# A change to a kernel

A Trainium2 kernel in Tile. Each change is traced through the code before it is run; then its result is given, and at the end why.

## The inputs

From the reference program:

~~~python
D_MODEL = 1024
BATCH = 1
SEQ = 2048
DEPTH = 1
D_MIX = D_MODEL
HEAD_DIM = 64
ATT_WIDTH = D_MIX // 2
N_Q_HEADS = ATT_WIDTH // HEAD_DIM
N_KV_HEADS = 2
Q_WIDTH = N_Q_HEADS * HEAD_DIM
KV_WIDTH = N_KV_HEADS * HEAD_DIM
HY_WIDTH = D_MIX - ATT_WIDTH
HY_ORDER = 2
IN_PROJ_WIDTH = Q_WIDTH + 2 * KV_WIDTH + (HY_ORDER + 1) * HY_WIDTH
D_FF = 4 * D_MODEL
GRID_W = 64
Q_BLOCK = 128
ROPE_THETA = 10000.0
SHORT_CONV = 3
FILTER_EMB = 33
FILTER_HIDDEN = 64
N_DIRS = 2
N_FILT = HY_ORDER * N_DIRS * HY_WIDTH
SHORT_DECAY_PCT = 0.3
LONG_DECAY_PCT = 1.5
DECAY_TARGET = 1e-2
EPS = 1e-6
kernel_name = 'hymba_attn_hyena_encoder'
~~~

## The kernel

This version passes the check below. Parts that the changes do not touch are left out, as marked.

~~~python
import math
from contextlib import ExitStack
from itertools import chain, islice
import numpy as np
import concourse.bass as bass
import concourse.tile as tile
from concourse import mybir
from concourse.masks import make_identity
F32 = mybir.dt.float32
F32R = mybir.dt.float32r
I32 = mybir.dt.int32
AF = mybir.ActivationFunctionType
ALU = mybir.AluOpType
AX = mybir.AxisListType
PSUM = bass.MemoryType.PSUM
DRAM = bass.MemoryType.DRAM
P = 128
SEQ = 2048
DM = 1024
NT = SEQ // P
ND = DM // P
HD = 64
NQ = 8
NKV = 2
G = NQ // NKV
QW = NQ * HD
HYW = 512
DFF = 4096
EPS = 1e-6
RSQRT_BITS = float(0x5F3759DF)
def f32(ap):
    return ap.bitcast(F32)
class Ctx:
    pass
def setup(tc, ctx, a):
    nc = tc.nc
    k = Ctx()
    k.nc, k.tc, k.a = nc, tc, a
    k.cpool = ctx.enter_context(tc.tile_pool(name="cpool", bufs=1))
    k.dram = ctx.enter_context(tc.tile_pool(name="dram", bufs=1, space=DRAM))
    k.ident = k.cpool.tile([P, P], F32, name="ident")
# ... lines 42 to 56 stand in the diff
    k.h2_d = k.dram.tile([SEQ, DM], F32, name="h2_d")
    k.mo_d = k.dram.tile([7, P, 4, 512], F32, name="mo_d")
    k.H_d = k.dram.tile([2, DFF // 512, 4, P, 2, 2, 2, P], F32, name="H_d")
    k.u_d = k.dram.tile([3 * HYW, SEQ], F32, name="u_d")
# ... lines 61 to 67 stand in the diff
        self.double = dict(double)
        assert sum(self.bufs.values()) + sum(self.double.values()) <= 8
        self.cm = k.tc.tile_pool(name=name, bufs=1, space=PSUM, reuse_waits="tile")
    def __enter__(self):
        self.pool = self.cm.__enter__()
        return self
    def __exit__(self, *e):
        return self.cm.__exit__(*e)
# ... lines 76 to 106 stand in the diff
        if i % n == n - 1:
            yield
def mixed(a, na, b, nb):
    while True:
        for gen, n, other in ((a, na, b), (b, nb, a)):
            for _ in range(n):
                if next(gen, "done") == "done":
# ... lines 114 to 119 stand in the diff
            return
def mm3(k, out, l_hi, l_lo, r_hi, r_lo, start, stop):
    mm = k.nc.tensor.matmul
    mm(out, l_hi, r_hi, start=start, stop=False)
    mm(out, l_hi, r_lo, start=False, stop=False)
    mm(out, l_lo, r_hi, start=False, stop=stop)
XL, FL = 1, 3
def qkv_proj(k, pa, ps, side):
    nc, a = k.nc, k.a
    x, w_in = a["x"][0], a["w_in"][0]
    k.g1 = k.cpool.tile([P, ND], F32, name="g1")
# ... lines 131 to 142 left out
    def load_w(c0, c1):
        for d in range(ND):
            raw = pa.tile([P, c1 - c0], F32, name=f"wraw{c0}", bufs=2)
            nc.sync.dma_start(out=raw[:], in_=w_in[d * P:(d + 1) * P, c0:c1])
            nc.scalar.mul(out=wh[:, d, c0:c1], in_=raw[:], mul=k.g1[:, d:d + 1])
            nc.vector.scalar_tensor_tensor(out=wl[:, d, c0:c1], in0=raw[:], scalar=k.g1[:, d:d + 1],
                                           in1=f32(wh[:, d, c0:c1]), op0=ALU.mult, op1=ALU.subtract)
    def load_x(t):
        xt = pa.tile([P, DM], F32, name="xt", bufs=2)
        nc.sync.dma_start(out=xt[:], in_=x[t * P:(t + 1) * P, :])
        return xt
    def normed(t, xt):
# ... lines 155 to 161 stand in the diff
        hi = pa.tile([P, ND, P], F32R, name="ah", bufs=2)
        lo = pa.tile([P, ND, P], F32R, name="al", bufs=2)
        for d0 in range(0, ND, 4):
            tp = ps.get("tp", "tp")
            for d in range(4):
                nc.tensor.transpose(tp[:, d * P:(d + 1) * P], xs[:, (d0 + d) * P:(d0 + d + 1) * P], k.ident[:])
# ... lines 168 to 170 left out
        for i, part in enumerate((hi, lo)):
            nc.sync.dma_start(out=k.aT_d[i, :, t * P:(t + 1) * P].rearrange("(d p) t -> p d t", p=P), in_=f32(part[:]))
        return hi, lo
    def project(hi, lo, c0, cw):
        o = ps.get("qk", "qkv")
        for d in range(ND):
            mm3(k, o[:, :cw], hi[:, d], lo[:, d], wh[:, d, c0:c0 + cw], wl[:, d, c0:c0 + cw], d == 0, d == ND - 1)
        return o
    NH = NQ + NKV
    def taken(t, oq, okv):
        y = pa.tile([P, NH, HD], F32, name="y", bufs=2)
        nc.scalar.copy(out=y[:, :NQ], in_=oq[:].rearrange("p (h e) -> p h e", e=HD))
        nc.scalar.copy(out=y[:, NQ:], in_=okv[:, :P].rearrange("p (h e) -> p h e", e=HD))
        vhl = pa.tile([P, NKV, 2, HD], F32R, name="vhl")
        vv = okv[:, P:2 * P].rearrange("p (h e) -> p h e", e=HD)
        nc.scalar.copy(out=vhl[:, :, 0], in_=vv)
# ... lines 187 to 191 left out
        cs = pa.tile([P, 2, HD], F32, name="cs", bufs=2)
        nc.sync.dma_start(out=cs[:], in_=a["rope"][t * P:(t + 1) * P])
        for i, s in enumerate((slice(0, NQ), slice(NQ, NH))):
            n = s.stop - s.start
            nc.gpsimd.tensor_mul(out=y[:, s], in0=y[:, s], in1=qkg[:, i:i + 1].to_broadcast([P, n, HD]))
        w = pa.tile([P, NH, HD], F32, name="w", bufs=2)
        nc.gpsimd.tensor_mul(out=w[:], in0=y[:], in1=cs[:, 0:1].to_broadcast([P, NH, HD]))
        return y, z, w, cs
# ... lines 200 to 206 stand in the diff
        for ax in range(2):
            for b in range(2):
                nc.vector.tensor_mul(out=zv[:, :, ax, b], in0=yv[:, :, ax, 1 - b],
                                     in1=sv[:, ax, b].unsqueeze(1).to_broadcast([P, NH, 16]))
# ... lines 211 to 213 left out
        nc.scalar.copy(out=hl[:, :, 0], in_=w[:])
# ... lines 215 to 223 left out
        tp = ps.get("tq", "tq", F32R)
# ... lines 225 to 228 left out
        nc.scalar.copy(out=qs[:], in_=f32(tp[:]).rearrange("p (h t) -> p h t", t=P))
        ts = slice(t * P, (t + 1) * P)
# ... lines 231 to 291 left out
        c0 = 768 + ct * P
        raw = pu.tile([P, ND, P], F32, name="uraw", bufs=2)
        nc.sync.dma_start(out=raw[:], in_=w_in[:, c0:c0 + P].rearrange("(d p) c -> p d c", p=P))
        def split():
            for d in range(ND):
                nc.scalar.mul(out=w[:, 0, d], in_=raw[:, d], mul=k.g1[:, d:d + 1])
                nc.gpsimd.tensor_mul(out=raw[:, d], in0=raw[:, d], in1=k.g1[:, d:d + 1].to_broadcast([P, P]))
                nc.gpsimd.tensor_sub(out=w[:, 1, d], in0=raw[:, d], in1=f32(w[:, 0, d]))
                yield
            nc.sync.dma_start(out=k.uw_d[ct], in_=f32(w[:]))
            yield
# ... lines 303 to 305 left out
    for _ in rest:
# ... lines 307 to 309 left out
        for ct in range(nct):
# ... lines 311 to 346 left out
    for part in range(2):
# ... lines 348 to 355 left out
    src = k.q_d[kv * G:(kv + 1) * G, :, t * P:(t + 1) * P].rearrange("h p t -> p h t")
# ... lines 357 to 366 left out
    fold = a1.tile([P, HD], F32, name="fold", bufs=1)
# ... lines 368 to 371 left out
    ones = a1.tile([P, P], F32R, name="ones", bufs=1)
# ... lines 373 to 389 left out
        nc.scalar.copy(out=u.q2[HD:], in_=s[HD:].rearrange("p (h t) -> p h t", t=P))
# ... lines 391 to 393 left out
        hi, lo = kt[u.kv, b]
# ... lines 395 to 400 left out
        nc.scalar.copy(out=ph[:], in_=p[:])
# ... lines 402 to 424 left out
        nc.vector.reciprocal(out=r[:], in_=f[:, 256:256 + G])
# ... lines 426 to 444 left out
    units, hold = [], []
    total = NKV * NT * 16
# ... lines 447 to 482 left out
NOP = 8
NRAW = 4
def mix_weights(k, pool, part):
    nc, a = k.nc, k.a
    wo, raws = [], []
    for c in range(4):
        r0 = (4 * part + c) * P
        raw = pool.tile([P, DM], F32, name="oraw", tag="raw", bufs=NRAW)
        (nc.scalar if part else nc.sync).dma_start(out=raw[:], in_=a["w_out"][0, r0:r0 + P, :])
        raws.append(raw)
    yield
    for c, raw in enumerate(raws):
        g = k.go[:, 4 * part + c:4 * part + c + 1]
        hi, lo = (k.wa.tile([P, DM], F32R, name="wo", tag="op", bufs=NOP) for _ in range(2))
        nc.scalar.mul(out=hi[:], in_=raw[:], mul=g)
# ... lines 498 to 504 stand in the diff
    nc.scalar.dma_start(out=k.go[:, 0:4], in_=a["attn_out_g"][0].rearrange("(c p) -> p c", p=P),
# ... lines 506 to 532 stand in the diff
    nc.sync.dma_start(out=hx[:], in_=k.z_d[1][:, t * P:(t + 1) * P].rearrange("(c p) t -> p c t", p=P))
    sq = k.wa.tile([P, 4, P], F32, name="sq")
# ... lines 535 to 541 stand in the diff
    d = ps.get("s", "op")
    js = slice(j * 512, (j + 1) * 512)
    for c in range(4):
        mm3(k, d[:], hi[:, c], lo[:, c], wo[c][0][:, js], wo[c][1][:, js], c == 0, c == 3)
        yield
# ... lines 547 to 560 stand in the diff
USES = 1, 2, 6, 7, 5, 3, 4
def products(n):
    return [(i - back, p) for i in range(n + 1) for p, back in CYCLE if 0 <= i - back < n]
def left_sums(engine, s1, s2, s3, s4, a11, a12, a21, a22):
    engine.tensor_add(out=s1, in0=a21, in1=a22)
    engine.tensor_sub(out=s2, in0=s1, in1=a11)
    engine.tensor_sub(out=s3, in0=a11, in1=a21)
    engine.tensor_sub(out=s4, in0=a12, in1=s2)
def right_sums(engine, t1, t2, t3, b11, b12, b22):
    engine.tensor_sub(out=t1, in0=b12, in1=b11)
    engine.tensor_sub(out=t2, in0=b22, in1=t1)
    engine.tensor_sub(out=t3, in0=b22, in1=b12)
M_SLOT = {1: 0, 2: 1, 3: 3, 4: 6, 5: 4, 6: 5, 7: 2}
def mix(k, mo, pool, ps, side, mlp):
    nc, a = k.nc, k.a
    g2 = pool.tile([P, ND], F32, name="g2", bufs=1)
    nc.scalar.dma_start(out=g2[:], in_=a["norm2_g"][0].rearrange("(d p) -> p d", p=P), allow_slow_non_contiguous=True)
    k.mh, k.ml = ([mo.tile([P, 4, 512], F32R, name=f"m{part}{i}", bufs=1) for i in range(7)] for part in "hl")
    order = [(half, i, s) for half in range(2) for i in range(4) for s in range(2)]
    tiles = [8 * half + 4 * s + i for half, i, s in order]
    weights = mix_weights(k, mo, 1)
# ... lines 582 to 588 stand in the diff
        nc.scalar.activation(out=m[:], in_=h[:], func=AF.Square, accum_out=ssq[:])
        r2 = rstd_from_root(k, pool, ssq[:], DM, 1, "r2")
        nc.vector.tensor_scalar_mul(out=m[:], in0=h[:], scalar1=r2[:])
# ... lines 592 to 624 left out
        cur = hx
# ... lines 626 to 646 left out
    raws, sums, ops, blk = {}, {}, {}, {}
    k.mi = None
    def load(n):
        raws[n] = []
        for i in range(2):
            raw = mo.tile([P, ND, P], F32, name="w1raw", tag="raw", bufs=NRAW)
            f0 = n % (NB // 2) * 256 + i * P
            nc.sync.dma_start(out=raw[:], in_=a["w_mlp_in"][0, :, f0:f0 + P].rearrange("(d p) f -> p d f", p=P))
            raws[n].append(raw)
# ... lines 656 to 667 left out
        nc.scalar.copy(out=op[:, 0], in_=sums[n][p])
        nc.vector.tensor_sub(out=op[:, 1], in0=sums[n][p], in1=f32(op[:, 0]))
        ops[n, p] = op
# ... lines 671 to 675 left out
        nc.scalar.copy(out=k.mh[j][:], in_=f32(k.ml[j][:]))
        nc.vector.tensor_sub(out=k.ml[j][:], in0=f32(k.ml[j][:]), in1=f32(k.mh[j][:]))
    def tile(name, bufs):
        return k.mi.tile([P, 512], F32, name=name, bufs=bufs)
    def add(x, u, name="r", bufs=4):
# ... lines 681 to 689 left out
        half, f = n // (NB // 2), n % (NB // 2)
# ... lines 691 to 694 left out
    def product(n, p):
        op, j, g = ops.pop((n, p)), M_SLOT[p], bank(p)
        for c in range(4):
            mm3(k, g, op[:, 0, c], op[:, 1, c], k.mh[j][:, c], k.ml[j][:, c], c == 0, c == 3)
        return g
# ... lines 700 to 718 left out
            b.p1 = tile("sn", 2)
# ... lines 720 to 742 left out
        half, q, i = n // (NQD * 4), n // 4 % NQD, n % 4
# ... lines 744 to 747 left out
        hi = pool.tile([P, 2, 2, 2, P], F32R, name="hh", bufs=4)
        if n == 0:
            final_tiles()
        lo = pool.tile([P, 2, 2, 2, P], F32R, name="hl", bufs=4)
        hops[n] = hi, lo
        nc.scalar.copy(out=hi[:], in_=st[:])
# ... lines 754 to 757 left out
        outs.append(pool.tile([P, DM], F32, name="o", bufs=2))
# ... lines 759 to 761 left out
        src = a["w_mlp_out"][0, f0:f0 + 256].rearrange("(k p) n -> p k n", p=P)
# ... lines 763 to 768 left out
        raw = wraw.pop((q, c))
# ... lines 770 to 785 left out
        ssq = pool.tile([P, 1], F32, name="fs", bufs=2)
# ... lines 787 to 805 left out
        half, q, i = n // (NQD * 4), n // 4, n % 4
# ... lines 807 to 817 left out
        hi, lo = hops.pop(n)
# ... lines 819 to 840 left out
    n = pool.tile([P, 512], F32, name="sn", bufs=2)
# ... lines 842 to 878 left out
    args = []
# ... lines 880 to 885 left out
    args = []
# ... lines 887 to 891 left out
        args = []
# ... lines 893 to 901 left out
def filter_taps(k, f1, ps):
# ... lines 903 to 909 left out
        nc.scalar.copy(out=w4h[:, c], in_=w4[:])
        nc.vector.tensor_sub(out=w4l[:, c], in0=w4[:], in1=f32(w4h[:, c]))
    dl = f1.tile([P, 16], F32, name="dl")
    nc.sync.dma_start(out=dl[:], in_=a["filt_deltas"][0].rearrange("(c p) -> p c", p=P),
                      allow_slow_non_contiguous=True)
    dn = f1.tile([P, 16], F32, name="dn")
# ... lines 916 to 921 stand in the diff
            tr = f1.tile([P, 512], F32, name="tr", bufs=2)
            nc.sync.dma_start(out=tr[:], in_=a["trow"][i:i + 1, s].to_broadcast([P, 512]))
            for o in range(2):
                for ct in range(4):
                    ci = o * 8 + i * 4 + ct
                    cs = slice(ct * P, (ct + 1) * P)
                    ex = f1.tile([P, 512], F32, name="ex", bufs=2)
                    nc.scalar.activation(out=ex[:], in_=tr[:], func=AF.Exp, scale=dn[:, ci:ci + 1])
                    d = ps.get("u", "ft")
                    for part, w in enumerate((w4h, w4l)):
                        nc.tensor.matmul(d[:], w[:, o * 2 + i, cs], k.hc[:, i, s], start=part == 0, stop=part == 1)
                    tp = f1.tile([P, 512], F32, name="taps", bufs=3)
# ... lines 934 to 1107 stand in the diff
        bl = c1.tile([P, 2, 512], F32R, name="bl", tag="al", bufs=AB)
        for half in range(2):
            tp = ps.get("s", "bt")
            for g in range(4):
                nc.tensor.transpose(tp[:, g * P:(g + 1) * P], A[:, (4 * gb + g) * 2 + half], k.ident[:])
            nc.scalar.copy(out=bh[:, half], in_=tp[:])
# ... lines 1114 to 1132 stand in the diff
    return p, q
def filter_features():
    f = np.float32
    t = np.linspace(0.0, 1.0, SEQ, dtype=f)
    bands = 16
    w = (f(2.0 * math.pi) * np.arange(SEQ, dtype=f) / f(SEQ)).astype(f)
    ang = (w[:, None] * np.linspace(1e-4, bands - 1, bands, dtype=f)[None, :]).astype(f)
    z = np.concatenate([t[:, None], np.cos(ang), -np.sin(ang)], axis=-1).astype(f)
    p, q = filter_positions()
    return (np.ascontiguousarray(np.concatenate([z[p].T, z[q].T], axis=0)),
            np.ascontiguousarray(np.stack([t[p], t[q]])))
def packed(n1, k1ri):
# ... lines 1145 to 1151 stand in the diff
    for c in range(32):
        ang, im, k1 = packed(n1, c)
        fwd[:, c] = -np.sin(ang) if im else np.cos(ang)
        inv[c, :] = (-np.sin(ang) if im else np.cos(ang)) * ((1.0 if k1 in (0, 16) else 2.0) / 4096.0)
    taps = np.zeros((4, 32, 32, 4))
    for c in range(4):
        taps[c, :, :, c] = fwd
# ... lines 1159 to 1176 stand in the diff
    half = HD // 2
    inv = np.float32(10000.0) ** (-np.arange(0, half, 2, dtype=np.float32) / np.float32(half))
    inv = inv.astype(np.float32)
    t = np.zeros((SEQ, 2, HD), np.float32)
    for i, pos in enumerate((row, col)):
        ang = (pos[:, None] * inv[None, :]).astype(np.float32)
        c, s = np.cos(ang), np.sin(ang)
        o = 32 * i
        t[:, 0, o:o + 16] = c
        t[:, 0, o + 16:o + 32] = c
        t[:, 1, o:o + 16] = -s
        t[:, 1, o + 16:o + 32] = s
# ... lines 1189 to 1196 stand in the diff
def encoder_layer(tc, a):
    with ExitStack() as ctx:
        k = setup(tc, ctx, a)
        with sbuf(k, "hid") as hid, sbuf(k, "early") as k.early:
            k.hc = hid.tile([P, 2, SEQ], F32R, name="hc")
# ... lines 1202 to 1220 stand in the diff
                        mix(k, mo, mx, ps, side, mlp)
                    with sbuf(k, "mi") as k.mi:
                        pump(mlp)
        with sbuf(k, "out") as out, Banks(k, "ps5", {}, {"x": 4}) as ps:
# ... lines 1225 to 1240 left out
~~~

## The check

Each version is built for the chip and then run in the instruction-level simulator with its race detector on. The run must end, and the outputs must be finite and agree with the reference within bounds. A version can fail by a data race, a semaphore race, a deadlock, NaN or inf, wrong values, a read of memory that it has not written, or a refusal by the build. The simulator fills memory that was never written with NaN and refuses most reads of bytes that still belong to an earlier tile. Tile gives a tile its slot at its first write; tiles of one tag take their slots in the order in which the code first writes them, while other ready work may be reordered; a deadlock over slots is found when the kernel is built.

## Change 1, to the kernel above

~~~diff
--- before.py
+++ after.py
@@ -42,15 +42,16 @@
     make_identity(nc, k.ident)
     k.identr = k.cpool.tile([P, P], F32R, name="identr")
     nc.vector.tensor_copy(out=k.identr[:], in_=k.ident[:])
+    k.norm = k.cpool.tile([P, 4], F32, name="norm")
     k.q_d = k.dram.tile([NQ, P, SEQ], F32, name="q_d")
     k.k_d = k.dram.tile([NKV, 2, P, SEQ], F32, name="k_d")
     k.v_d = k.dram.tile([NT, P, NKV, P], F32, name="v_d")
     k.aT_d = k.dram.tile([2, DM, SEQ], F32, name="aT_d")
     k.att_d = k.dram.tile([SEQ, QW], F32, name="att_d")
-    k.tw_d = k.dram.tile([2, 17, P, 2, 3, P], F32, name="tw_d")
+    k.tw_d = k.dram.tile([2, 17, P, 2, 2, P], F32, name="tw_d")
+    k.d4_d = k.dram.tile([2, P, 2, 2, P], F32, name="d4_d")
     k.h_d = k.dram.tile([SEQ, DM], F32, name="h_d")
     k.taps_d = k.dram.tile([2, HYW, 2 * SEQ], F32, name="taps_d")
-    k.nrm_d = k.dram.tile([2, HYW], F32, name="nrm_d")
     k.F_d = k.dram.tile([2, 17, P, 2, HYW], F32, name="F_d")
     k.z_d = [k.dram.tile([HYW, SEQ], F32, name=f"z_d{i}") for i in range(2)]
     k.uw_d = k.dram.tile([3 * HYW // P, P, 2, ND, P], F32, name="uw_d")
@@ -61,7 +62,6 @@
     return k
 def sbuf(k, name, bufs=1, **kw):
     return k.tc.tile_pool(name=name, bufs=bufs, reuse_waits="tile", **kw)
-RS = lambda *a: rstd_from_root(*a)
 class Banks:
     def __init__(self, k, name, single, double=()):
         self.bufs = {**dict(single), **dict(double)}
@@ -76,31 +76,24 @@
     def get(self, tag, name, dtype=F32):
         shape = [P, 2, 512] if tag in self.double else [P, 512]
         return self.pool.tile(shape, dtype, name=name, tag=tag, bufs=self.bufs[tag])
-def rstd_of(k, pool, ssq, n, width, name):
+def rstd_steps(k, pool, ssq, n, width, name, got):
     nc = k.nc
     y = pool.tile([P, width], F32, name=name + "y")
-    r = pool.tile([P, width], F32, name=name)
+    r = pool.tile([P, width], F32, name=name, bufs=2)
     e = pool.tile([P, width], F32, name=name + "e")
     nc.vector.tensor_scalar(out=y[:], in0=ssq, scalar1=1.0 / n, scalar2=EPS, op0=ALU.mult, op1=ALU.add)
-    nc.vector.tensor_scalar(out=r[:].bitcast(I32), in0=y[:].bitcast(I32), scalar1=-0.5, scalar2=RSQRT_BITS,
-                            op0=ALU.mult, op1=ALU.add)
-    for _ in range(3):
-        nc.vector.tensor_mul(out=e[:], in0=r[:], in1=r[:])
-        nc.vector.scalar_tensor_tensor(out=e[:], in0=e[:], scalar=-0.5, in1=y[:], op0=ALU.mult, op1=ALU.mult)
-        nc.vector.scalar_tensor_tensor(out=r[:], in0=e[:], scalar=1.5, in1=r[:], op0=ALU.add, op1=ALU.mult)
-    return r
-def rstd_from_root(k, pool, ssq, n, width, name):
-    nc = k.nc
-    y = pool.tile([P, width], F32, name=name + "y")
-    r = pool.tile([P, width], F32, name=name)
-    e = pool.tile([P, width], F32, name=name + "e")
-    nc.vector.tensor_scalar(out=y[:], in0=ssq, scalar1=1.0 / n, scalar2=EPS, op0=ALU.mult, op1=ALU.add)
+    yield
     nc.scalar.activation(out=e[:], in_=y[:], func=AF.Sqrt)
+    yield
     nc.vector.reciprocal(out=r[:], in_=e[:])
     nc.vector.tensor_mul(out=e[:], in0=r[:], in1=r[:])
     nc.vector.scalar_tensor_tensor(out=e[:], in0=e[:], scalar=-0.5, in1=y[:], op0=ALU.mult, op1=ALU.mult)
     nc.vector.scalar_tensor_tensor(out=r[:], in0=e[:], scalar=1.5, in1=r[:], op0=ALU.add, op1=ALU.mult)
-    return r
+    got.append(r)
+def rstd_from_root(*args):
+    got = []
+    pump(rstd_steps(*args, got), 3)
+    return got[0]
 def spaced(gen, n):
     for i, _ in enumerate(gen):
         yield
@@ -114,6 +107,9 @@
                     yield from other
                     return
                 yield
+def in_order(tc):
+    e = mybir.EngineType
+    return tc.manual_schedule(engines={e.PE, e.DVE, e.Activation, e.Pool})
 def pump(gen, n=1):
     for _ in range(n):
         if gen is None or next(gen, "done") == "done":
@@ -155,7 +151,7 @@
         xs = pa.tile([P, DM], F32, name="xs", bufs=XL + 1)
         ssq = pa.tile([P, 1], F32, name="ssq")
         nc.scalar.activation(out=xs[:], in_=xt[:], func=AF.Square, accum_out=ssq[:])
-        r = RS(k, pa, ssq[:], DM, 1, "rstd")
+        r = rstd_from_root(k, pa, ssq[:], DM, 1, "rstd")
         nc.scalar.mul(out=xs[:], in_=xt[:], mul=r[:])
         return xs
     def turned(t, xs):
@@ -200,7 +196,7 @@
     def norm_rope(t, y, z, w, cs):
         ss = pa.tile([P, NH], F32, name="ss")
         nc.vector.tensor_reduce(out=ss[:], in_=z[:], axis=AX.X, op=ALU.add)
-        r = RS(k, pa, ss[:], HD, NH, "qr")
+        r = rstd_from_root(k, pa, ss[:], HD, NH, "qr")
         yv = y[:].rearrange("p h (a b e) -> p h a b e", a=2, b=2)
         zv = z[:].rearrange("p h (a b e) -> p h a b e", a=2, b=2)
         sv = cs[:, 1].rearrange("p (a b e) -> p a b e", a=2, b=2)
@@ -498,7 +494,7 @@
         nc.vector.scalar_tensor_tensor(out=lo[:], in0=raw[:], scalar=g, in1=f32(hi[:]),
                                        op0=ALU.mult, op1=ALU.subtract)
         wo.append((hi, lo))
-    yield wo
+        yield wo
 def mix_setup(k, pool):
     nc, a = k.nc, k.a
     k.go = k.wa.tile([P, 8], F32, name="go")
@@ -506,27 +502,32 @@
                         allow_slow_non_contiguous=True)
     nc.scalar.dma_start(out=k.go[:, 4:8], in_=a["hy_out_g"][0].rearrange("(c p) -> p c", p=P),
                         allow_slow_non_contiguous=True)
-    k.ones = k.wa.tile([P, 1], F32, name="ones")
-    nc.vector.memset(k.ones[:], 1.0)
-    *_, k.wo0 = mix_weights(k, pool, 0)
+    nc.vector.tensor_mul(out=k.go[:, 4:8], in0=k.go[:, 4:8], in1=k.norm[:])
+    k.norm2 = k.wa.tile([P, 4], F32, name="norm2")
+    nc.vector.tensor_mul(out=k.norm2[:], in0=k.norm[:], in1=k.norm[:])
+    k.weights = mix_weights(k, pool, 0)
+    next(k.weights)
 def operand_parts(k, src):
     hi = k.wa.tile([P, 4, P], F32R, name="oh", bufs=2)
     lo = k.wa.tile([P, 4, P], F32R, name="ol", bufs=2)
     k.nc.scalar.copy(out=hi[:], in_=src)
     k.nc.vector.tensor_sub(out=lo[:], in0=src, in1=f32(hi[:]))
     return hi, lo
-def att_operands(k, ps, t):
+def att_operands(k, ps, t, got):
     nc = k.nc
     ax = k.wa.tile([P, QW], F32, name="mx", bufs=2)
     nc.sync.dma_start(out=ax[:], in_=k.att_d[t * P:(t + 1) * P, :])
+    yield
+    yield
     sq = k.wa.tile([P, 4, P], F32, name="sq")
     ssq = k.wa.tile([P, 1], F32, name="assq", bufs=2)
     nc.scalar.activation(out=sq[:].rearrange("p c t -> p (c t)"), in_=ax[:], func=AF.Square, accum_out=ssq[:])
-    r = rstd_from_root(k, k.wa, ssq[:], QW, 1, "ar")
     tp = ps.get("s", "at")
     for c in range(4):
         nc.tensor.transpose(tp[:, c * P:(c + 1) * P], ax[:, c * P:(c + 1) * P], k.ident[:])
-    return (*operand_parts(k, tp[:].rearrange("p (c t) -> p c t", t=P)), r)
+    yield
+    got.extend(operand_parts(k, tp[:].rearrange("p (c t) -> p c t", t=P)))
+    yield from rstd_steps(k, k.wa, ssq[:], QW, 1, "ar", got)
 def hy_operands(k, ps, t):
     nc = k.nc
     hx = k.wa.tile([P, 4, P], F32, name="mx", bufs=2)
@@ -535,7 +536,7 @@
     nc.scalar.activation(out=sq[:], in_=hx[:], func=AF.Square)
     sp = ps.get("s", "ss")
     for c in range(4):
-        nc.tensor.matmul(sp[:, 0:1], sq[:, c], k.ones[:], start=c == 0, stop=c == 3)
+        nc.tensor.matmul(sp[:, 0:1], sq[:, c], k.norm2[:, c:c + 1], start=c == 0, stop=c == 3)
     r = rstd_from_root(k, k.wa, sp[:, 0:1], QW, 1, "ar")
     return (*operand_parts(k, hx[:]), r)
 def project(k, ps, j, h, wo, hi, lo, r):
@@ -547,14 +548,18 @@
     k.nc.vector.scalar_tensor_tensor(out=h, in0=d[:], scalar=r[:], in1=h, op0=ALU.mult, op1=ALU.add)
 def att_part(k, pool, ps, ts):
     nc, x = k.nc, k.a["x"][0]
-    ops = att_operands(k, ps, ts[0])
+    ops = []
+    yield from att_operands(k, ps, ts[0], ops)
     for i, t in enumerate(ts):
-        nxt = att_operands(k, ps, ts[i + 1]) if i + 1 < len(ts) else None
+        nxt = []
+        steps = att_operands(k, ps, ts[i + 1], nxt) if i + 1 < len(ts) else iter(())
         for j in range(2):
             at = slice(t * P, (t + 1) * P), slice(j * 512, (j + 1) * 512)
-            h = pool.tile([P, 512], F32, name="h", bufs=3)
+            h = pool.tile([P, 512], F32, name="h", bufs=HB)
             nc.sync.dma_start(out=h[:], in_=x[at])
-            yield from project(k, ps, j, h[:], k.wo0, *ops)
+            for _ in project(k, ps, j, h[:], k.wo0, *ops):
+                pump(steps)
+                yield
             nc.sync.dma_start(out=k.h_d[at], in_=h[:])
         ops = nxt
 CYCLE = (5, 1), (1, 0), (2, 0), (3, 1), (6, 0), (4, 1), (7, 0)
@@ -582,7 +587,7 @@
     next(weights)
     pump(side, 10 ** 6)
     hx = hy_operands(k, ps, tiles[0])
-    wo = next(weights)
+    *_, wo = weights
     def normed(h):
         m = mo.tile([P, DM], F32, name="m", tag="raw", bufs=NRAW)
         ssq = pool.tile([P, 1], F32, name="r2s", bufs=2)
@@ -916,6 +921,10 @@
     nc.vector.tensor_scalar_mul(out=dn[:], in0=dl[:], scalar1=-1.0)
     nc.vector.tensor_tensor(out=dn[:], in0=dn[:], in1=dl[:], op=ALU.min)
     ab = f1.tile([P, 2, 4, 8], F32, name="ab")
+    first = f1.tile([P, 2, 4], F32, name="first")
+    skip = f1.tile([P, 2, 4], F32, name="skip")
+    nc.sync.dma_start(out=skip[:], in_=a["hy_skip_d"][0].rearrange("o (c p) -> p o c", p=P),
+                      allow_slow_non_contiguous=True)
     for b in range(4):
         s = slice(b * 512, (b + 1) * 512)
         for i in range(2):
@@ -934,174 +943,292 @@
                     nc.vector.tensor_mul(out=tp[:], in0=d[:], in1=ex[:])
                     if i == 1 and b == 0:
                         nc.vector.memset(tp[:, 0:1], 0.0)
+                    if i == 0 and b == 0:
+                        nc.vector.tensor_copy(out=first[:, o, ct:ct + 1], in_=tp[:, 0:1])
                     nc.sync.dma_start(out=k.taps_d[o, cs, i * SEQ + b * 512:i * SEQ + (b + 1) * 512], in_=tp[:])
                     nc.scalar.activation(out=ex[:], in_=tp[:], func=AF.Abs,
                                          accum_out=ab[:, o, ct, 4 * i + b:4 * i + b + 1])
                     yield
-    nrm = f1.tile([P, 8], F32, name="nrm")
-    nc.vector.tensor_reduce(out=nrm[:], in_=ab[:].rearrange("p o c b -> p (o c) b"), axis=AX.X, op=ALU.add)
-    nc.vector.reciprocal(out=nrm[:], in_=nrm[:])
-    nc.sync.dma_start(out=k.nrm_d[:].rearrange("o (c p) -> p (o c)", p=P), in_=nrm[:],
-                      allow_slow_non_contiguous=True)
-RE, IM, NI = 0, 1, 2
-AB, XB, TB = 2, 4, 2
-def dft_weights(k, pool, k1, half, split):
+    total = f1.tile([P, 2, 4], F32, name="total")
+    nc.vector.tensor_reduce(out=total[:], in_=ab[:], axis=AX.X, op=ALU.add)
+    nc.vector.tensor_mul(out=skip[:], in0=skip[:], in1=total[:])
+    nc.vector.tensor_add(out=first[:], in0=first[:], in1=skip[:])
+    for o in range(2):
+        nc.sync.dma_start(out=k.taps_d[o, :, 0:1].rearrange("(c p) t -> p c t", p=P), in_=first[:, o].unsqueeze(2),
+                          allow_slow_non_contiguous=True)
+    nc.vector.tensor_mul(out=k.norm[:], in0=total[:, 0], in1=total[:, 1])
+    nc.vector.reciprocal(out=k.norm[:], in_=k.norm[:])
+AB, TB, RB = 2, 3, 3
+FEED_F, FEED_C, HB = (6, 5), (3, 4), 3
+HF = P // 2
+EDGES = 0, 16
+def edge_tile(pool):
+    return pool.tile([P, 2, 2, P], F32R, name="te", bufs=2)
+class Tables:
+    def __init__(self, k, pool, half, new):
+        self.k, self.pool, self.half, self.new = k, pool, half, new
+        self.keys = [*EDGES, *range(1, 16)]
+        self.raw, self.ready = [], {}
+        for _ in EDGES:
+            self.load()
+    def start(self):
+        for _ in EDGES:
+            self.split()
+        self.load()
+    def part(self, n):
+        if n == 2:
+            return edge_tile(self.pool)
+        return self.pool.tile([P, 2, 1, P], F32R, name=f"tw{self.half}", bufs=TB)
+    def load(self):
+        if not self.keys:
+            return
+        nc, half, k1 = self.k.nc, self.half, self.keys.pop(0)
+        n = 2 if k1 in EDGES else 1
+        if not self.new:
+            self.ready[k1] = t = self.part(n)
+            nc.sync.dma_start(out=f32(t[:, :, :n]), in_=self.k.tw_d[half, k1, :, :, :n])
+            return
+        raw = self.pool.tile([P, 2, P], F32, name=f"traw{half}", bufs=RB)
+        if n == 2:
+            nc.sync.dma_start(out=raw[:], in_=self.k.a["dft_edges"][half, k1 // 16])
+        else:
+            nc.sync.dma_start(out=raw[:, 0], in_=self.k.a["dft_turns"][half, k1 - 1])
+        self.raw.append((k1, n, raw))
+    def split(self):
+        if not self.raw:
+            return
+        nc = self.k.nc
+        k1, n, raw = self.raw.pop(0)
+        self.ready[k1] = t = self.part(n)
+        nc.scalar.copy(out=t[:, 0, :n], in_=raw[:, :n])
+        nc.vector.tensor_sub(out=t[:, 1, :n], in0=raw[:, :n], in1=f32(t[:, 0, :n]))
+        nc.sync.dma_start(out=self.k.tw_d[self.half, k1, :, :, :n], in_=f32(t[:, :, :n]))
+    def ahead(self):
+        self.split()
+        self.load()
+def blocks(ap):
+    return ap.rearrange("c t -> (c t)").rearrange("(g p m) -> p g m", p=P, m=P)
+class Feed:
+    def __init__(self, k, name, table, src, engines, bufs, wait=0):
+        self.k, self.engines = k, engines
+        self.xb, self.eb = bufs
+        self.pool = sbuf(k, name, side="right")
+        self.mem = self.pool.__enter__()
+        self.table = self.mem.tile([P, table.shape[1]], F32, name="table")
+        k.nc.sync.dma_start(out=self.table[:], in_=table)
+        self.src = [(blocks(v), gb) for v in src for gb in range(v.shape[0] * v.shape[1] // (4 * P * P))]
+        self.limit = len(self.src) - wait
+        self.loaded = self.folded = self.used = 0
+        self.x, self.e = [], []
+        self.fill()
+    def fill(self, fold=True):
+        more = True
+        while more:
+            more = False
+            if self.loaded < self.limit and self.loaded - self.folded < self.xb:
+                view, gb = self.src[self.loaded]
+                x = self.mem.tile([P, 4, P], F32, name="x", bufs=self.xb)
+                self.k.nc.sync.dma_start(out=x[:], in_=view[:, 4 * gb:4 * gb + 4])
+                self.x.append(x)
+                self.loaded += 1
+                more = True
+            if fold and self.x and self.folded - self.used < self.eb - 1:
+                self.e.append(self.fold(self.x.pop(0)))
+                self.folded += 1
+                more = True
+    def fold(self, x):
+        engine = self.engines[self.folded % len(self.engines)](self.k.nc)
+        e = self.mem.tile([P, 4, P], F32, name="e", bufs=self.eb)
+        back = x[:][:, :, ::-1][:, :, :HF]
+        engine.tensor_add(out=e[:, :, :HF], in0=x[:, :, :HF], in1=back)
+        engine.tensor_sub(out=e[:, :, HF:], in0=x[:, :, :HF], in1=back)
+        return e
+    def get(self):
+        self.fill()
+        self.used += 1
+        return self.e.pop(0)
+    def close(self):
+        self.pool.__exit__(None, None, None)
+def unload(k, A, s, n):
     nc = k.nc
-    t = pool.tile([P, 2, 3, P], F32R, name=f"tw{half}", bufs=TB)
-    if not split:
-        nc.sync.dma_start(out=f32(t[:]), in_=k.tw_d[half, k1])
-        return t
-    raw = pool.tile([P, 3, P], F32, name=f"traw{half}", bufs=2)
-    nc.sync.dma_start(out=raw[:], in_=k.a["twid"][k1, half])
-    nc.scalar.copy(out=t[:, 0], in_=raw[:])
-    nc.vector.tensor_sub(out=t[:, 1], in0=raw[:], in1=f32(t[:, 0]))
-    nc.sync.dma_start(out=k.tw_d[half, k1], in_=f32(t[:]))
-    return t
+    to = A[:, 4 * n:4 * n + 4]
+    dst = to.rearrange("p g (k r c) -> p (g k) r c", r=2, c=4)
+    src = s[:].rearrange("p (k r c) -> p k r c", r=2, c=4)
+    copy, scale = ((nc.scalar.copy, nc.scalar.mul), (nc.vector.tensor_copy, nc.vector.tensor_scalar_mul))[n % 2]
+    copy(to[:HF].rearrange("p g m -> p (g m)"), s[:HF])
+    copy(dst[HF:, :, 0], src[HF:, :, 1])
+    scale(dst[HF:, :, 1], src[HF:, :, 0], -1.0)
 def accum(k, out, terms):
     n = len(terms)
     for i, (t, m, r_hi, r_lo) in enumerate(terms):
         mm3(k, out, t[:, 0, m], t[:, 1, m], r_hi, r_lo, i == 0, i == n - 1)
 def by_freq(ap):
     return ap.rearrange("p g (f c) -> p f g c", c=4)
-def freq_split(k, pool, A, j, engine):
+def freq_split(k, pool, A, j, engines, bufs):
     nc = k.nc
     src = by_freq(A)[:, 2 * j:2 * j + 2]
-    hi = pool.tile([P, 2, HYW], F32R, name="ah", bufs=AB)
-    lo = pool.tile([P, 2, HYW], F32R, name="al", bufs=AB)
-    h4 = hi[:].rearrange("p f (g c) -> p f g c", c=4)
+    hi = pool.tile([P, 2, HYW], F32R, name="ah", bufs=bufs)
+    lo = pool.tile([P, 2, HYW], F32R, name="al", bufs=bufs)
+    h4, l4 = (t[:].rearrange("p f (g c) -> p f g c", c=4) for t in (hi, lo))
     nc.scalar.copy(out=h4, in_=src)
-    engine.tensor_sub(out=lo[:].rearrange("p f (g c) -> p f g c", c=4), in0=src, in1=f32(h4))
+    if len(engines) == 1:
+        engines[0](nc).tensor_sub(out=l4, in0=src, in1=f32(h4))
+    else:
+        for i, e in enumerate(engines):
+            e(nc).tensor_sub(out=l4[:, i], in0=src[:, i], in1=f32(h4[:, i]))
     return hi, lo
-def fwd_dft(k, pool, ps, split, j, new):
+def fwd_dft(k, ps, tables, split, j):
     hi, lo = split
     res = []
-    if j == 0:
-        for i, k1 in enumerate((0, 16)):
-            t = dft_weights(k, pool, k1, 0, new)
-            d = ps.get("x", "X")
-            for ri in range(2):
-                accum(k, d[:, ri], [(t, ri, hi[:, i], lo[:, i])])
-            res.append((k1, d))
-    else:
-        t = dft_weights(k, pool, j, 0, new)
+    for i, k1 in enumerate(EDGES if j == 0 else (j,)):
+        t = tables.ready.pop(k1)
         d = ps.get("x", "X")
-        re = (hi[:, 0], lo[:, 0])
-        im = (hi[:, 1], lo[:, 1])
-        accum(k, d[:, 0], [(t, RE, *re), (t, NI, *im)])
-        accum(k, d[:, 1], [(t, IM, *re), (t, RE, *im)])
-        res.append((j, d))
+        for ri in range(2):
+            m, at = (ri, i ^ ri) if j == 0 else (0, ri)
+            accum(k, d[:, ri], [(t, m, hi[:, at], lo[:, at])])
+        res.append((k1, d))
     return res
+def taps_ahead(k, ps):
+    with sbuf(k, "ft", side="right") as ft:
+        yield from filter_taps(k, ft, ps)
+    k.feed = Feed(k, "tx", k.a["dft_taps"], [k.taps_d[0], k.taps_d[1]], FOLD, FEED_F)
 def filter_dft(k, g1, ps, side):
     nc, a = k.nc, k.a
-    dt = g1.tile([P, P], F32, name="dt")
-    nc.scalar.dma_start(out=dt[:], in_=a["dft_taps"])
     A = g1.tile([P, P, P], F32, name="A")[:]
+    rot = g1.tile([P, 17, 3], F32, name="rot")
+    nc.scalar.dma_start(out=rot[:], in_=a["dft_shift"])
     for o in range(2):
-        sc = g1.tile([P, 2, HYW], F32, name="sc", bufs=2)
-        nc.scalar.dma_start(out=sc[:, 0], in_=k.nrm_d[o:o + 1].to_broadcast([P, HYW]))
-        nc.scalar.dma_start(out=sc[:, 1], in_=a["hy_skip_d"][0, o:o + 1].to_broadcast([P, HYW]))
-        tv = k.taps_d[o].rearrange("c t -> (c t)").rearrange("(g p m) -> p g m", p=P, m=P)
+        tables = Tables(k, g1, 0, o == 0)
         for gb in range(32):
-            x = g1.tile([P, 4, P], F32, name="tx", bufs=8)
-            nc.sync.dma_start(out=x[:], in_=tv[:, 4 * gb:4 * gb + 4])
             s = ps.get("s", "fs")
+            e = k.feed.get()
             for g in range(4):
-                nc.tensor.matmul(s[:, g * P:(g + 1) * P], x[:, g], dt[:], start=True, stop=True)
-            h = A[:, 4 * gb:4 * gb + 4].rearrange("p g m -> p (g m)")
-            if gb % 2:
-                nc.scalar.copy(out=h, in_=s[:])
-            else:
-                nc.vector.tensor_copy(out=h, in_=s[:])
-        nxt = freq_split(k, g1, A, 0, nc.gpsimd)
+                nc.tensor.matmul(s[:, g * P:(g + 1) * P], e[:, g], k.feed.table[:], start=True, stop=True)
+            unload(k, A, s, gb)
+            if o == 0 and 8 <= gb < 16 and gb % 2:
+                k.wo0 = next(k.weights)
+            if o == 0 and gb >= 24:
+                pump(side)
+            if gb == 20:
+                tables.start()
+            if o == 0 and gb == 28:
+                d4 = g1.tile([P, 2, HYW], F32, name="F", bufs=3)[:, 0].rearrange("p (q h m) -> p q h m", q=2, m=P)
+                nc.sync.dma_start(out=d4, in_=a["idft"])
+                parts = [g1.tile([P, 2, HYW], F32R, name="ah", bufs=AF_BUFS)[:, 0]
+                         .rearrange("p (q h m) -> p q h m", q=2, m=P) for _ in range(2)]
+                nc.scalar.copy(out=parts[0], in_=d4)
+                nc.vector.tensor_sub(out=parts[1], in0=d4, in1=f32(parts[0]))
+                for i in range(2):
+                    nc.sync.dma_start(out=k.d4_d[i], in_=f32(parts[i]))
+        if o == 0:
+            k.feed.fill()
+        else:
+            k.feed.close()
+            k.feed = Feed(k, "ux", a["dft_data"], [k.u_d[0:HYW], k.z_d[0]], (gps,), FEED_C, 16)
+        parts = [freq_split(k, g1, A, j, SPLIT_F[j % 2], AF_BUFS) for j in range(AHEAD_F)]
+        pump(side, PUMP_F[0])
         for j in range(16):
-            cur = nxt
-            if j < 15:
-                nxt = freq_split(k, g1, A, j + 1, nc.gpsimd)
-            pump(side, 1)
-            for k1, d in fwd_dft(k, g1, ps, cur, j, o == 0):
+            tables.ahead()
+            if j + AHEAD_F < 16:
+                parts.append(freq_split(k, g1, A, j + AHEAD_F, SPLIT_F[(j + AHEAD_F) % 2], AF_BUFS))
+            for k1, d in fwd_dft(k, ps, tables, parts.pop(0), j):
                 f = g1.tile([P, 2, HYW], F32, name="F", bufs=3)
-                nc.vector.tensor_mul(out=f[:], in0=d[:], in1=sc[:, 0:1].to_broadcast([P, 2, HYW]))
-                nc.vector.tensor_add(out=f[:, 0], in0=f[:, 0], in1=sc[:, 1])
+                nc.scalar.mul(out=f[:], in_=d[:], mul=rot[:, k1, 0:1])
+                for ri in range(2):
+                    nc.vector.scalar_tensor_tensor(out=f[:, ri], in0=d[:, 1 - ri], scalar=rot[:, k1, 1 + ri:2 + ri],
+                                                   in1=f[:, ri], op0=ALU.mult, op1=ALU.add)
                 nc.sync.dma_start(out=k.F_d[o, k1], in_=f[:])
-PUMP_J = 4, 1, 3, 8, 0
+            pump(side, PUMP_F[1])
+def vec(nc):
+    return nc.vector
+def gps(nc):
+    return nc.gpsimd
+FOLD = gps, vec, gps, gps
+SPLIT_F = (vec, gps), (vec, gps)
+SPLIT_C = vec, gps
+PUMP_F = 6, 1
+AF_BUFS, AHEAD_F = 3, 2
+FB, YB = 3, 3
+FOLD_C = 8
+PUMP_C = 4, 1, 3, 0
 def conv(k, o, c1, ps, side):
     nc, a = k.nc, k.a
-    if o == 0:
-        k.dd = c1.tile([P, 2 * P], F32, name="dd")
-        nc.scalar.dma_start(out=k.dd[:], in_=a["dft_data"])
-        d4 = c1.tile([P, 2, P], F32, name="d4")
-        nc.scalar.dma_start(out=d4[:], in_=a["idft"])
-        k.d4h = c1.tile([P, 2, P], F32R, name="d4h")
-        k.d4l = c1.tile([P, 2, P], F32R, name="d4l")
-        nc.vector.tensor_copy(out=k.d4h[:], in_=d4[:])
-        nc.vector.tensor_sub(out=k.d4l[:], in0=d4[:], in1=f32(k.d4h[:]))
-    def blocks(ap):
-        return ap.rearrange("c t -> (c t)").rearrange("(g p m) -> p g m", p=P, m=P)
-    pump(side, PUMP_J[3])
-    src = blocks(k.u_d[0:HYW] if o == 0 else k.z_d[0])
     gate = blocks(k.u_d[(o + 1) * HYW:(o + 2) * HYW])
     dst = blocks(k.z_d[o])
     A = c1.tile([P, P, P], F32, name="A")[:]
     Af = by_freq(A)
     for gb in range(16):
-        x = c1.tile([P, 4, P], F32, name="x", bufs=XB)
-        nc.sync.dma_start(out=x[:], in_=src[:, 4 * gb:4 * gb + 4])
-        for g2 in range(0, 4, 2):
+        if gb == 8:
+            fwd, inv = Tables(k, c1, 0, False), Tables(k, c1, 1, o == 0)
+        if gb == 14:
+            fwd.start()
+            inv.start()
+        e = k.feed.get()
+        for b in range(2):
             s = ps.get("s", "cs")
             for g in range(2):
-                nc.tensor.matmul(s[:, g * 256:(g + 1) * 256], x[:, g2 + g], k.dd[:], start=True, stop=True)
-            c0 = (4 * gb + g2) * 2
-            h = A[:, c0:c0 + 4].rearrange("p g m -> p (g m)")
-            if g2:
-                nc.scalar.copy(out=h, in_=s[:])
-            else:
-                nc.vector.tensor_copy(out=h, in_=s[:])
+                nc.tensor.matmul(s[:, g * 256:(g + 1) * 256], e[:, 2 * b + g], k.feed.table[:], start=True, stop=True)
+            unload(k, A, s, 2 * gb + b)
+    k.feed.fill()
     def product(k1, d):
-        F = c1.tile([P, 2, HYW], F32, name="F", bufs=2)
-        nc.sync.dma_start(out=F[:], in_=k.F_d[o, k1])
-        t1 = c1.tile([P, 2, HYW], F32, name="t1", bufs=2)
-        t2 = c1.tile([P, 2, HYW], F32, name="t2", bufs=1)
-        nc.vector.tensor_mul(out=t1[:], in0=d[:], in1=F[:])
-        for ri in range(2):
-            nc.vector.tensor_mul(out=t2[:, ri], in0=d[:, ri], in1=F[:, 1 - ri])
-        nc.gpsimd.tensor_sub(out=t1[:, 0], in0=t1[:, 0], in1=t1[:, 1])
-        nc.gpsimd.tensor_add(out=t1[:, 1], in0=t2[:, 0], in1=t2[:, 1])
-        yh = c1.tile([P, 2, HYW], F32R, name="yh", bufs=3)
-        yl = c1.tile([P, 2, HYW], F32R, name="yl", bufs=3)
-        nc.scalar.copy(out=yh[:], in_=t1[:])
-        nc.vector.tensor_sub(out=yl[:], in0=t1[:], in1=f32(yh[:]))
+        F = c1.tile([P, 2, HYW], F32, name="F", bufs=FB)
+        y = F[:]
+        nc.sync.dma_start(out=y, in_=k.F_d[o, k1])
+        t2 = c1.tile([P, 2, HYW], F32, name="t2", bufs=2)
+        nc.vector.tensor_mul(out=t2[:], in0=d[:], in1=y[:, ::-1])
+        return F, t2, d
+    def product_sums(F, t2, d):
+        y = F[:]
+        nc.vector.tensor_mul(out=y, in0=d[:], in1=y)
+        nc.gpsimd.tensor_sub(out=y[:, 0], in0=y[:, 0], in1=y[:, 1])
+        nc.gpsimd.tensor_add(out=y[:, 1], in0=t2[:, 0], in1=t2[:, 1])
+        return F
+    def product_split(F):
+        yh = c1.tile([P, 2, HYW], F32R, name="yh", bufs=YB)
+        yl = c1.tile([P, 2, HYW], F32R, name="yl", bufs=YB)
+        nc.scalar.copy(out=yh[:], in_=F[:])
+        nc.vector.tensor_sub(out=yl[:], in0=F[:], in1=f32(yh[:]))
         return yh, yl
     def put(f, s):
         nc.scalar.copy(out=Af[:, f], in_=s[:].rearrange("p (g c) -> p g c", c=4))
     def inverse(j, ys):
-        if j == 0:
-            for i, k1 in enumerate((0, 16)):
-                t = dft_weights(k, c1, k1, 1, o == 0)
-                yh, yl = ys[i]
+        for i, k1 in enumerate(EDGES if j == 0 else (j,)):
+            t = inv.ready.pop(k1)
+            yh, yl = ys[i]
+            if j == 0:
                 s = ps.get("s", "b")
-                accum(k, s[:], [(t, RE, yh[:, 0], yl[:, 0]), (t, IM, yh[:, 1], yl[:, 1])])
+                accum(k, s[:], [(t, ri, yh[:, ri], yl[:, ri]) for ri in range(2)])
                 put(i, s)
-            return
-        t = dft_weights(k, c1, j, 1, o == 0)
-        yh, yl = ys[0]
-        for ri in range(2):
-            s = ps.get("s", "b")
-            terms = [(t, RE, yh[:, ri], yl[:, ri]), (t, IM if ri == 0 else NI, yh[:, 1 - ri], yl[:, 1 - ri])]
-            accum(k, s[:], terms)
-            put(2 * j + ri, s)
-    hold = []
-    nxt = freq_split(k, c1, A, 0, nc.vector)
+                continue
+            for ri in range(2):
+                s = ps.get("s", "b")
+                accum(k, s[:], [(t, 0, yh[:, ri], yl[:, ri])])
+                put(2 * j + ri, s)
+    raw, hold = [], []
+    def split_next():
+        j, ys = raw.pop(0)
+        hold.append((j, [product_split(y) for y in ys]))
+    nxt = freq_split(k, c1, A, 0, SPLIT_C, AB)
+    pump(side, PUMP_C[0])
     for j in range(16):
-        cur = nxt
+        fwd.ahead()
+        if j > 1:
+            inv.ahead()
+        got = [product(k1, d) for k1, d in fwd_dft(k, ps, fwd, nxt, j)]
         if j < 15:
-            nxt = freq_split(k, c1, A, j + 1, nc.vector)
-        pump(side, PUMP_J[0] if j in (1, 2) else PUMP_J[1])
-        hold.append((j, [product(k1, d) for k1, d in fwd_dft(k, c1, ps, cur, j, False)]))
-        if len(hold) > 2:
+            nxt = freq_split(k, c1, A, j + 1, SPLIT_C, AB)
+        got = [product_sums(*x) for x in got]
+        if raw:
+            split_next()
+        raw.append((j, got))
+        if len(hold) > 1:
             inverse(*hold.pop(0))
-    for h in hold:
-        pump(side, PUMP_J[2])
-        inverse(*h)
+        pump(side, PUMP_C[1])
+    split_next()
+    while hold:
+        inv.ahead()
+        inverse(*hold.pop(0))
+        pump(side, PUMP_C[2])
     def turned(gb):
         r = []
         bh = c1.tile([P, 2, 512], F32R, name="bh", tag="ah", bufs=AB)
@@ -1114,19 +1241,33 @@
             nc.vector.tensor_sub(out=bl[:, half], in0=tp[:], in1=f32(bh[:, half]))
             r.append((bh[:, half], bl[:, half]))
         return r
+    d4 = [edge_tile(c1) for _ in range(2)]
+    for part, t in enumerate(d4):
+        nc.sync.dma_start(out=f32(t[:]), in_=k.d4_d[part])
     nxt = turned(0)
     for gb in range(16):
         cur = nxt
         if gb < 15:
             nxt = turned(gb + 1)
-        pump(side, PUMP_J[4] * (gb % 2))
-        gx = c1.tile([P, 4, P], F32, name="gx", tag="x", bufs=XB)
-        nc.sync.dma_start(out=gx[:], in_=gate[:, 4 * gb:4 * gb + 4])
-        yo = ps.get("x", "yo")[:, 0]
-        for half, (bh, bl) in enumerate(cur):
-            mm3(k, yo, k.d4h[:, half], k.d4l[:, half], bh, bl, half == 0, half == 1)
-        nc.vector.tensor_mul(out=gx[:], in0=yo.rearrange("p (g m) -> p g m", m=P), in1=gx[:])
-        nc.sync.dma_start(out=dst[:, 4 * gb:4 * gb + 4], in_=gx[:])
+        pump(side, PUMP_C[3] * (gb % 2))
+        tag, bufs = (("F", FB), ("yh", YB), ("yl", YB))[gb % 3]
+        both = c1.tile([P, 2, HYW], F32, name="both", tag=tag, bufs=bufs)
+        gx, y = (both[:, i].rearrange("p (g m) -> p g m", m=P) for i in range(2))
+        nc.sync.dma_start(out=gx, in_=gate[:, 4 * gb:4 * gb + 4])
+        yo = ps.get("x", "yo")[:, 0].rearrange("p (q g m) -> p q g m", q=2, m=HF)
+        for q in range(2):
+            for half in range(2):
+                bh, bl = (b.rearrange("p (g q m) -> p q g m", q=2, m=HF)[:, q] for b in cur[half])
+                mm3(k, yo[:, q], d4[0][:, q, half], d4[1][:, q, half], bh, bl, half == 0, half == 1)
+        odd = c1.tile([P, 2, HYW], F32, name="odd", tag="t2", bufs=2)[:, 0, :4 * HF].rearrange("p (g m) -> p g m", m=HF)
+        nc.scalar.copy(out=odd, in_=yo[:, 1])
+        nc.vector.tensor_add(out=y[:, :, :HF], in0=yo[:, 0], in1=odd)
+        nc.vector.tensor_sub(out=y[:, :, ::-1][:, :, :HF], in0=yo[:, 0], in1=odd)
+        nc.gpsimd.tensor_mul(out=gx, in0=y, in1=gx)
+        nc.sync.dma_start(out=dst[:, 4 * gb:4 * gb + 4], in_=gx)
+        if o == 0:
+            k.feed.limit += 1
+            k.feed.fill(gb >= FOLD_C)
 def filter_positions():
     p = np.arange(SEQ)
     q = (SEQ - p) % SEQ
@@ -1145,7 +1286,7 @@
     k1, im = (k1ri // 2, k1ri % 2) if k1ri > 1 else (16 * k1ri, 0)
     return 2.0 * np.pi * ((n1 * k1) % 32) / 32.0, im, k1
 def dft_tables():
-    f = np.float32
+    f32 = np.float32
     fwd = np.zeros((32, 32))
     inv = np.zeros((32, 32))
     n1 = np.arange(32)
@@ -1159,18 +1300,31 @@
     data = np.zeros((8, 16, 2, 32, 4))
     for c in range(8):
         data[c, :, c // 4, :, c % 4] = fwd[:16]
-    idft = np.zeros((32, 4, 2, 8, 16))
+    idft = np.zeros((32, 4, 2, 2, 8, 16))
     for half in range(2):
         for c in range(4):
-            idft[:, c, half, half * 4 + c, :] = inv[:, :16]
-    n2 = np.arange(128)
-    tw = np.zeros((17, 2, 128, 3, 128))
-    for k1 in range(17):
-        ang = -2.0 * np.pi * ((n2[:, None] * (k1 + 32 * n2[None, :])) % 4096) / 4096.0
-        for i, v in enumerate((np.cos(ang), np.sin(ang), -np.sin(ang))):
-            tw[k1, 0, :, i], tw[k1, 1, :, i] = v, v.T
-    return (taps.reshape(P, P).astype(f), data.reshape(P, 2 * P).astype(f), idft.reshape(P, 2, P).astype(f),
-            tw.astype(f))
+            idft[:, c, 0, half, half * 4 + c] = inv[:, :16]
+            idft[:2, c, 1, half, half * 4 + c] = -inv[:2, :16]
+            idft[2::2, c, 1, half, half * 4 + c] = inv[3::2, :16]
+            idft[3::2, c, 1, half, half * 4 + c] = -inv[2::2, :16]
+    k1, k2 = np.arange(17)[:, None], np.arange(P)[None, :]
+    ang = 2.0 * np.pi * (k1 + 32 * k2) / 4096.0
+    at = (np.arange(HF) - 63.5)[:, None]
+    turns = np.zeros((2, 15, P, P))
+    edges = np.zeros((2, 2, P, 2, P))
+    for f in range(17):
+        cs, sn = np.cos(at * ang[f]), np.sin(at * ang[f])
+        if f in EDGES:
+            i = f // 16
+            edges[0, i, :HF, 0], edges[0, i, HF:, 1] = cs, (-sn if i else sn)
+            edges[1, i, :, 0, :HF], edges[1, i, :, 1, HF:] = cs.T, sn.T
+        else:
+            turns[0, f - 1] = np.concatenate([cs, sn])
+            turns[1, f - 1] = turns[0, f - 1].T
+    shift = np.stack([np.cos(63.5 * ang), np.sin(63.5 * ang), -np.sin(63.5 * ang)], -1).transpose(1, 0, 2)
+    return {"dft_taps": taps.reshape(P, P).astype(f32), "dft_data": data.reshape(P, 2 * P).astype(f32),
+            "idft": idft.reshape(P, 2, 2, P).astype(f32), "dft_turns": turns.astype(f32),
+            "dft_edges": edges.astype(f32), "dft_shift": np.ascontiguousarray(shift.astype(f32))}
 def rope_table():
     row = np.repeat(np.arange(SEQ // 64, dtype=np.float32), 64)
     col = np.tile(np.arange(64, dtype=np.float32), SEQ // 64)
@@ -1189,8 +1343,7 @@
     return t
 def constants():
     z, t = filter_features()
-    taps, data, idft, tw = dft_tables()
-    return {"rope": rope_table(), "zT": z, "trow": t, "dft_taps": taps, "dft_data": data, "idft": idft, "twid": tw}
+    return {"rope": rope_table(), "zT": z, "trow": t, **dft_tables()}
 INPUTS = ["x", "norm1_g", "w_in", "q_norm_g", "k_norm_g", "hy_conv_w", "hy_conv_b", "filt_w1", "filt_b1",
           "filt_w2", "filt_b2", "filt_w3", "filt_b3", "filt_w4", "filt_freq", "filt_deltas", "hy_skip_d",
           "attn_out_g", "hy_out_g", "w_out", "norm2_g", "w_mlp_in", "w_mlp_out", "final_g"]
@@ -1202,19 +1355,21 @@
             with sbuf(k, "p1", 2) as p1, sbuf(k, "f1") as f1:
                 with Banks(k, "ps1", {"tp": 2, "qk": 3, "tq": 2, "fl": 1}) as ps:
                     qkv_proj(k, p1, ps, filter_hidden(k, f1, ps))
-            with sbuf(k, "at") as at, sbuf(k, "up") as up, sbuf(k, "ft") as ft:
+            with sbuf(k, "at") as at, sbuf(k, "up") as up:
                 with Banks(k, "ps2", {"st": 2, "sc": 3, "o": 1, "u": 2}) as ps:
-                    taps = filter_taps(k, ft, ps)
+                    taps = taps_ahead(k, ps)
                     attention(k, at, ps, chain(islice(spaced(taps, 1), 16), mixed(taps, MA, u_proj(k, up, ps), MB)))
         with sbuf(k, "wa") as k.wa:
             with sbuf(k, "hp") as hp, Banks(k, "ps3", {"s": 4}, {"x": 2}) as ps:
                 side = att_part(k, hp, ps, list(range(NT)))
                 with sbuf(k, "fd") as fd:
                     mix_setup(k, fd)
-                    filter_dft(k, fd, ps, side)
-                with sbuf(k, "cv") as cv:
+                    with in_order(tc):
+                        filter_dft(k, fd, ps, side)
+                with sbuf(k, "cv") as cv, in_order(tc):
                     conv(k, 0, cv, ps, side)
                     conv(k, 1, cv, ps, side)
+                k.feed.close()
                 with sbuf(k, "mo") as mo:
                     mlp = mlp_in(k, mo, ps)
                     with sbuf(k, "mx") as mx:
~~~

### Trace

1. The hunks in order.
- Setup: adds `k.norm` [P,4]. `tw_d` shrinks to [2,17,P,2,2,P], `d4_d` is new and `nrm_d` goes.
- Norm helpers: `rstd_steps` is a generator with two yields, and `r` has 2 bufs. `rstd_from_root` pumps it 3 times. `in_order` puts PE, DVE, Activation and Pool under `manual_schedule`.
- `mix_weights` yields per c. `mix_setup` adds `norm2` and scales `go[:,4:8]`. `att_operands` becomes a generator, pumped inside `project`.
- `filter_taps`: adds `first`, `skip` and `total`, and writes tap 0 again.
- DFT: adds `Tables` (tags `te` with 2 bufs, `tw0`/`tw1` with 3, `traw*` with 3), `Feed` (right-side pools), `unload`, and folded tables.
- `conv`: merges tags into `F`, `t2`, `yh`, `yl` and `te`.
- Constants: new folded arrays. Driver: both the filter DFT and the convs run under `in_order`.

2. Does `rstd_from_root` return an unfinished `r`? `pump(..., 3)` makes three `next` calls: up to the first yield, up to the second, then to the end, where `got.append(r)` runs. `got[0]` exists.

3. Do the attention operands finish before use? `att_operands` has three yields and `rstd_steps` two, so six pumps finish it. `project` yields 4 times per j over 2 j, so 8 pumps happen. `ops` is then hi, lo, r. `oh`, `ol` and `ar` have 2 bufs for current plus next. This closes.

4. Is `k.wo0` complete at its first read? `next(k.weights)` in `mix_setup` passes the bare yield. The condition `8 <= gb < 16 and gb % 2` holds at gb 9, 11, 13 and 15, four times. The side generator is pumped from gb 24. In `mix`, `*_, wo = weights` takes the last yield.

5. Normalisation. The filter is now (h + skip·total) without the division, so z_d[1] is too large by total0·total1. `k.norm` is the reciprocal of that product, `go` takes it once and `norm2` weighs the squares. `first` comes from `tp[:, 0:1]` at i=0, b=0, and its DMA follows the plain taps DMA to the same DRAM tile, which Tile tracks. The algebra holds.

6. Fold algebra, j ≥ 1. Partitions below 64 hold Sr, Si. Above, `unload` writes Di and −Dr. Weights [cos; sin] give Sr·cos + Di·sin and Si·cos − Dr·sin, the centred transform. For j = 0, k1 = 16, ri = 1: `at = i ^ ri` = 0, whose upper half holds the k1=16 difference, and the table has −sin. For k1 = 0, ri = 1, slot 1 holds −D0 and the table has +sin. `rot` then gives dr·cos + di·sin and di·cos − dr·sin. The filter alone is rotated, and the inverse is centred. Consistent.

7. `Feed` counts. Taps: 512·4096/65536 = 32 blocks per order, so 64 gets. Data: 16 + 16 with `wait` 16, and each trailing gb of conv 0 raises `limit` by one, ending at 32. With eb=4 at most 3 folded tiles are ahead, so a fold never needs the slot of a tile whose matmul is still to be written. This closes.

8. Space in conv 0, bytes per partition. c1: A 65536, ah+al 16384, F 12288, t2 8192, yh+yl 24576, tw0+tw1 6144, te 4096, traw1 3072, together 140288. wa is about 47360, h 6144, the ux feed 1024+6144+8192 = 15360. The sum is 209152. About 208 KiB, 212992, is usable, leaving 3840. The printed cpool tiles take 512+512+32+32 = 1088. Other cpool tiles may be in lines left out. The old conv, counted likewise, held 154624+47328+6144 = 208096, so growth is about 1 KiB. No overflow follows from the printed lines.

9. Slots of `te` in the filter pass. One `Tables` lives in g1. At o=0, `tables.start()` at gb 20 splits edges 0 and 16 into two `te` tiles, both popped at j = 0. At o=1 the next `Tables` loads two more, after those uses. Two bufs suffice.

10. Slots of `te` in conv 0. At gb 8, `fwd, inv = Tables(k, c1, 0, False), Tables(k, c1, 1, o == 0)`. Both use pool c1, and `edge_tile` gives both the same name `te` with `bufs=2`, whatever the half. `fwd` has `new` False, so its constructor's two `load()` calls do `self.ready[k1] = t = self.part(n)` and DMA into them. te#0 (k1=0) and te#1 (k1=16) fill both slots. `inv` has `new` True and loads only `traw1`.

11. At gb 14, `fwd.start()` finds `raw` empty and loads k1=1 into `tw0`. `inv.start()` calls `split()` twice: `self.ready[k1] = t = self.part(n)` asks for te#2 and te#3, and the first write is `nc.scalar.copy(out=t[:, 0, :n], in_=raw[:, :n])`. It needs a slot of te#0 or te#1.

12. What frees those? Only the matmuls of `fwd_dft` at j = 0, via `tables.ready.pop(k1)`. They read `hi` and `lo` from `freq_split(k, c1, A, 0, ...)`, whose `nc.scalar.copy(out=h4, in_=src)` is written after the gb loop. A also needs `unload` of gb 14 and 15, where even n runs on ScalarE. All of these are later ScalarE instructions than the te#2 copy.

13. Could reordering rescue this? The conv stands inside `with sbuf(k, "cv") as cv, in_order(tc):`, which names `e.Activation`. ScalarE keeps written order, and the Trainium skill's PSUM page calls its queue strict FIFO. So the te#2 copy waits for te#0's matmuls, these wait for the `freq_split` copy, and that copy stands behind te#2's. The cycle is closed with no timing in it.

14. Could the two halves have distinct tags? `part` uses `name=f"tw{self.half}"` only for n = 1; for n = 2 it calls `edge_tile(self.pool)`, with no half in the name. The hold-back of `inv.ahead()` to j > 1 comes after `start()`, so it does not help. In conv 1, `inv` has `new` False and its edges load by sync DMA, off the manual engines; that is a different case, reached later.

15. Remaining places. `d4` reuses `te` after all inverses, which is fine. PSUM is 4 + 2·2 = 8 banks. `both` reuses F/yh/yl slots after their readers are written.

16. Weighing: the arithmetic and counts hold. The four edge tiles wanted from two `te` slots in conv 0, with ScalarE pinned to written order, form a wait cycle on every schedule. The forecast is that slot assignment finds this deadlock at build time, before any value is computed. The remaining doubt is how strictly `manual_schedule` holds ScalarE's order.

Verdict before the run: it deadlocks (chance of passing: 9 in 100).

### Result

The version deadlocked.

~~~text
DeadlockException: Deadlock detected!
Tile h_16743 (needed by I-16744, InstDMACopy from kernel.py::559) is waiting for a slot of tag 'h' (without tag= or offset=, a tile's tag is its name) of pool 'hp' (bufs=3); all of that tag's slots are held by h_16122, h_16452, h_16551.
Tile tw0_16558 (needed by I-16559, InstDMACopy from kernel.py::989) is waiting for a slot of tag 'tw0' (without tag= or offset=, a tile's tag is its name) of pool 'cv' (bufs=3); all of that tag's slots are held by tw0_16406, tw0_16474, tw0_16520.
Tile traw1_16564 (needed by I-16565, InstDMACopy from kernel.py::995) is waiting for a slot of tag 'traw1' (without tag= or offset=, a tile's tag is its name) of pool 'cv' (bufs=3); all of that tag's slots are held by traw1_16306, traw1_16308, traw1_16416.
Tile F_16573 (needed by I-16574, InstDMACopy from kernel.py::1176) is waiting for a slot of tag 'F' (without tag= or offset=, a tile's tag is its name) of pool 'cv' (bufs=3); all of that tag's slots are held by F_16490, F_16494, F_16529.
Tile mx_17134 (needed by I-17135, InstDMACopy from kernel.py::519) is waiting for a slot of tag 'mx' (without tag= or offset=, a tile's tag is its name) of pool 'wa' (bufs=2); all of that tag's slots are held by mx_16458, mx_16749.
Tile te_16408 (needed by I-16409, InstTensorCopy from kernel.py::1003) is waiting for a slot of tag 'te' (without tag= or offset=, a tile's tag is its name) of pool 'cv' (bufs=2); all of that tag's slots are held by te_16302, te_16304.
Tile cs_16436 (needed by I-16437, InstMatmult from kernel.py::1170) is waiting for a slot of tag 's' of pool 'ps3' (bufs=4); all of that tag's slots are held by cs_16418, cs_16424, cs_16430, op_16124.
If the tiles on a line above must be live at the same time, raise bufs= for their tag or give some of them another tag.
  line 1392, in kernel: with tile.TileContext(nc) as tc:
~~~

## Trying a fix

Steps 10 to 13 found this fault: te_16408 (I-16409, InstTensorCopy) is the first edge tile that `inv.start()` splits, and te_16302 and te_16304 are the two `fwd` edges that hold tag `te`. This repair places that split after the j = 0 `fwd_dft`; two more slots would exceed step 8's margin.

~~~diff
--- before.py
+++ after.py
@@ -1163,5 +1163,4 @@
         if gb == 14:
             fwd.start()
-            inv.start()
         e = k.feed.get()
         for b in range(2):
@@ -1213,5 +1212,7 @@
     for j in range(16):
         fwd.ahead()
-        if j > 1:
+        if j == 1:
+            inv.start()
+        elif j > 1:
             inv.ahead()
         got = [product(k1, d) for k1, d in fwd_dft(k, ps, fwd, nxt, j)]
~~~

At j = 1 both forward edge tiles have had their matmuls written, so the ScalarE copy waits only on earlier work. `inverse(0)` comes at j = 2, and key 1 is split there, before j = 3 needs it. In conv 1 `start()` only loads key 1, while the inverse edge DMAs wait outside the manual engines. No bytes are added. A numerical or race fault hidden by the deadlock remains the main risk. Chance of passing: 82 in 100.

The patched version passed the check.

The run confirms that the moved start breaks the wait cycle and that the rest of the change passes the check; the patched version was not run on a chip. The patch cures the fault, with every pool unchanged. It gives up the early start of the inverse table in both convs: in conv 0 the edge splits no longer precede the frequency loop. By the code, a call straight after `fwd_dft` at j = 0 would also break the cycle; that placement was not run.

## Why change 1 failed

The rule joins the code with the slot report: a first write on an engine held to written order must not wait for a slot whose last readers need a later instruction of that same engine. Before the change, separate `tw0` and `tw1` tags, tiles asked for near their use and the absence of `in_order` protected these lines.

On a chip. The build stops while the instructions are being ordered, so no program exists and nothing reaches a chip.

The trace in hindsight. The forecast was right, by the real cause. Steps 10 to 13 decided it and hold. The byte sums of step 8 (140288, 209152, 3840 left) and the six pumps of step 3 recount correctly. The result settles step 16's doubt about how firmly `manual_schedule` holds ScalarE. Step 8 left the unseen `cpool` tiles open; the patched version, with the same pools, fits. Step 14's remark that conv 1 is a different case was not reached in the failing version; the patched version leaves those edge loads at gb 8 and passes, which bears it out.

To carry over. When an engine is held to written order, count the slots of the tag that are held at each early first write on it, and check that what frees them does not depend, directly or through another engine, on an instruction written later on that same engine.
